# A change to a kernel

A Trainium2 kernel in Tile for eight cores. Each change is traced through the code before it is run; then its result is given, and at the end why.

## The inputs

From the reference program:

~~~python
D_MODEL = 2048
BATCH = 1
SEQ = 256
DEPTH = 1
MIX_WIDTH = D_MODEL
POOL_WIDTH = D_MODEL // 2
POOL_WINDOWS = (2, 4, 8, 16)
N_POOL_GROUPS = len(POOL_WINDOWS)
POOL_GROUP_DIM = POOL_WIDTH // N_POOL_GROUPS
HGRN_WIDTH = MIX_WIDTH - POOL_WIDTH
HGRN_EXPAND = 128
HGRN_HEADS = HGRN_WIDTH // HGRN_EXPAND
HGRN_HEAD_I = HGRN_WIDTH // HGRN_HEADS
HGRN_QK = HGRN_HEADS * HGRN_EXPAND
IN_WIDTH = POOL_WIDTH + 2 * HGRN_QK + 2 * HGRN_WIDTH
CHUNK = 64
D_FF = 5632
N_MOD = 9
EPS = 1e-6
kernel_name = "hybrid_pool_hgrn2_macaron_adaln"
_drawn_inputs = setup_float32
def setup_float32(seed: int = 0) -> dict:
    key = jax.random.key(0)
    ks = jax.random.split(key, 20)
    L, D = DEPTH, D_MODEL
    nrm = jax.random.normal
    return {
        "x": nrm(ks[0], (BATCH, SEQ, D), jnp.float32),
        "c": nrm(ks[1], (BATCH, D), jnp.float32),
        "w_ada": nrm(ks[2], (L, D, N_MOD * D), jnp.float32) * (0.5 * D ** -0.5),
        "b_ada": nrm(ks[3], (L, N_MOD * D), jnp.float32) * 0.01,
        "norm1_w": 1.0 + 0.02 * nrm(ks[4], (L, D), jnp.float32),
        "ffn1_gate": nrm(ks[5], (L, D, D_FF), jnp.float32) * D ** -0.5,
        "ffn1_up": nrm(ks[6], (L, D, D_FF), jnp.float32) * D ** -0.5,
        "ffn1_down": nrm(ks[7], (L, D_FF, D), jnp.float32) * D_FF ** -0.5,
        "norm2_w": 1.0 + 0.02 * nrm(ks[8], (L, D), jnp.float32),
        "w_in": nrm(ks[9], (L, D, IN_WIDTH), jnp.float32) * D ** -0.5,
        "pool_w": nrm(ks[10], (L, N_POOL_GROUPS, POOL_GROUP_DIM, POOL_GROUP_DIM), jnp.float32) * POOL_GROUP_DIM ** -0.5,
        "pool_scale": 1.0 + 0.1 * nrm(ks[11], (L, POOL_WIDTH), jnp.float32),
        "lb_logits": 0.1 * nrm(ks[12], (L + 1, HGRN_QK), jnp.float32),
        "gnorm_w": 1.0 + 0.02 * nrm(ks[13], (L, HGRN_HEAD_I), jnp.float32),
        "w_out": nrm(ks[14], (L, MIX_WIDTH, D), jnp.float32) * MIX_WIDTH ** -0.5,
        "norm3_w": 1.0 + 0.02 * nrm(ks[15], (L, D), jnp.float32),
        "ffn2_gate": nrm(ks[16], (L, D, D_FF), jnp.float32) * D ** -0.5,
        "ffn2_up": nrm(ks[17], (L, D, D_FF), jnp.float32) * D ** -0.5,
        "ffn2_down": nrm(ks[18], (L, D_FF, D), jnp.float32) * D_FF ** -0.5,
        "final_norm_w": 1.0 + 0.02 * nrm(ks[19], (D,), jnp.float32),
    }
def setup_float32(seed=0):
    import zlib
    import numpy as np
    out = dict(_drawn_inputs(seed))
    spreads = {}
    factors = {'b_ada': 5.355,
     'norm1_w': 8.0,
     'norm2_w': 8.0,
     'pool_scale': 9.099,
     'lb_logits': 8.0,
     'gnorm_w': 27.175,
     'norm3_w': 31.44,
     'final_norm_w': 25.599}
    for name, (base, spread) in spreads.items():
        noise = np.random.default_rng([zlib.crc32(name.encode()), seed]).standard_normal(out[name].shape)
        drawn = base * np.exp(spread * noise) if base else spread * noise
        out[name] = __import__('jax').numpy.asarray(drawn.astype(out[name].dtype))
    for name, factor in factors.items():
        out[name] = (out[name] * factor).astype(out[name].dtype)
    return out
def setup_inputs():
    return {k: jnp.asarray(v).astype(jnp.bfloat16) for k, v in setup_float32(0).items()}
~~~

## The kernel

This version passes the check below. Parts that the changes do not touch are left out, as marked.

~~~python
from contextlib import ExitStack
import numpy as np
import ml_dtypes
import concourse.bass as bass
import concourse.tile as tile
from concourse import mybir
BF = mybir.dt.bfloat16
F32 = mybir.dt.float32
AF = mybir.ActivationFunctionType
OP = mybir.AluOpType
AX = mybir.AxisListType
G = [list(range(8))]
D = 2048
EPS = 1e-6
WINDOWS = (2, 4, 8, 16)
LO_LEVELS = (16, 8, 4, 2, 1)
MESH = ("core_a", "core_b", "hbm")
def input_shard_spec():
    return {
        "ffn1_gate": (None, None, MESH),
        "ffn1_up": (None, None, MESH),
        "ffn1_down": (None, MESH, None),
        "ffn2_gate": (None, None, MESH),
        "ffn2_up": (None, None, MESH),
        "ffn2_down": (None, MESH, None),
    }
def _pool_table():
    t = np.arange(256)
    out = np.zeros((4, 256, 256), np.float32)
    for g, w in enumerate(WINDOWS):
        s = t[:, None]
        m = (s <= t[None, :]) & (s > t[None, :] - w)
        out[g] = m / np.minimum(t + 1, w)[None, :]
        out[g] -= np.eye(256)
    return out.astype(ml_dtypes.bfloat16)
def _mask_table():
    p = np.arange(128) % 32
    t = np.arange(32)
    m = np.zeros((128, 6, 32), np.float32)
    for l, b in enumerate(LO_LEVELS):
        same = (p[:, None] // (2 * b)) == (t[None, :] // (2 * b))
        m[:, l] = same & ((p[:, None] % (2 * b)) < b) & ((t[None, :] % (2 * b)) >= b)
    m[:, 5] = p[:, None] == t[None, :]
    return m.astype(ml_dtypes.bfloat16), (np.arange(128)[:, None] // 32 == np.arange(128)[None, :] // 32).astype(ml_dtypes.bfloat16)
def _decay_table():
    cols = []
# ... lines 47 to 55 left out
    for t in range(128):
        v = np.zeros(128, np.float32)
        v[t + 1:] = 1
        cols.append(v)
    for t in range(128):
        v = np.zeros(128, np.float32)
        v[:t + 1] = 1
        cols.append(v)
    return np.stack(cols, 1).astype(ml_dtypes.bfloat16)
def kernel(tc, ins, outs):
    nc = tc.nc
    pid = nc.partition_id()
    t_ident = nc.inline_tensor(np.eye(128, dtype=ml_dtypes.bfloat16), name="c_ident")
    t_pool = nc.inline_tensor(_pool_table(), name="c_pool")
    masks = _mask_table()
    t_mask = nc.inline_tensor(masks[0], name="c_mask")
    t_bmask = nc.inline_tensor(masks[1], name="c_bmask")
    t_decay = nc.inline_tensor(_decay_table(), name="c_decay")
    issued = []
    def load(out, in_, cost):
        d = nc.sync.dma_start(out=out, in_=in_)
        total = cost
        for prev, pc in reversed(issued):
            if total >= 3.3:
                tc.add_manual_dep(
# ... lines 81 to 87 left out
    with tc.sbuf_pool(name="one", bufs=1) as one, tc.sbuf_pool(name="rot", bufs=2) as rot, \
# ... lines 89 to 91 left out
        def S(shape, dt, name):
            return one.tile(shape, dt, name=name)
# ... lines 94 to 97 left out
        def L(shape, dt, name):
            return cur[0].tile(shape, dt, name=name)
        def next_stage(name):
            stage.close()
            cur[0] = stage.enter_context(tc.sbuf_pool(name=name, bufs=1, reuse_waits="tile"))
        ident = S([128, 128], BF, "ident")
# ... lines 104 to 110 left out
        for T in range(2):
# ... lines 112 to 118 left out
        bmask = S([128, 128], BF, "bmask")
        ptab = S([128, 2, 256], BF, "ptab")
        decay = S([128, 1152], BF, "decay")
        xo = L([128, 2, 256], BF, "xo")
        def late_smalls():
            sy = nc.sync.dma_start
            sy(out=xo[:], in_=x_in[:, bass.ds(pid * 256, 256)].rearrange("(a p) d -> p a d", p=128))
            sy(out=smb[0:2, :], in_=own(ins["norm2_w"][0]))
            sy(out=smb[2:4, :], in_=own(ins["norm3_w"][0]))
            sy(out=smb[4:6, :], in_=own(ins["final_norm_w"]))
            sy(out=smb[6:7, :], in_=ins["gnorm_w"][:, :])
            sy(out=smb[7:9, :], in_=ins["lb_logits"][:, bass.ds(pid * 128, 128)])
            sy(out=smb[9:11, :], in_=ins["pool_scale"][0, bass.ds((pid // 2) * 256, 256)].rearrange("(a b) -> a b", b=128))
            sy(out=mask[:], in_=t_mask[:, :, :])
            sy(out=bmask[:], in_=t_bmask[:, :])
            sy(out=ptab[:], in_=t_pool[bass.ds(pid // 2, 1), :, :].rearrange("o (a p) t -> p (o a) t", p=128))
            sy(out=decay[:], in_=t_decay[:, :])
        idle = S([128, 512], BF, "idle")
        nc.gpsimd.memset(idle[:], 0.0)
        def keep_clock(n):
            ps = pmm.tile([128, 512], F32, name="mm")
            for _ in range(n):
                nc.tensor.matmul(ps[:], lhsT=idle[:, 0:128], rhs=idle[:], start=True, stop=True)
        ones = S([128, 128], BF, "ones")
        nc.vector.memset(ones[:], 1.0)
# ... lines 144 to 149 left out
        wd = S([128, 6, D], BF, "wd")
        nc.gpsimd.memset(wd[0:64, 5, :], 0.0)
        xT = S([128, 2, 256], F32, "xT")
        send = [S([128, 8, 256], BF, f"send{T}") for T in range(2)]
        rb = [S([128, 8, 256], BF, f"rb{T}") for T in range(2)]
        ub = [S([128, 8, 260], BF, f"ub{T}") for T in range(2)]
        ub2 = [S([128, 8, 260], BF, f"ub2{T}") for T in range(2)]
        um = [S([128, 260], BF, f"um{T}") for T in range(2)]
        for T in range(2):
            nc.vector.memset(um[T][:], 0.0)
        mrecv = S([128, 8, 4], F32, "mrecv")
        ssrecv = [S([128, 8, 1], F32, f"ssrecv{i}") for i in range(4)]
        mod = S([128, 9, 2], F32, "mod")
        table = nc.scalar.preload_act_table_set
        table("natural_log_exp_and_others")
        cols = S([128, 47], F32, "cols")
        cact = S([128, 16], BF, "cact")
        w_ada = ins["w_ada"][0]
        def ada_load(j):
            w = adap.tile([128, 16, 256], BF, name="wada")
            src = w_ada[:, bass.ds(pid * 256 + j * D, 256)].rearrange("(k p) f -> p k f", p=128)
            for h in range(2):
                load(w[:, 8 * h:8 * h + 8, :], src[:, 8 * h:8 * h + 8, :], 1.6)
            return w
        def ada_mm(j, w):
            ps = pmm.tile([128, 512], F32, name="mm")
            for c in range(2):
                for k in range(16):
                    nc.tensor.matmul(ps[:, c:c + 1], lhsT=w[:, k, 128 * c:128 * c + 128], rhs=cact[:, k:k + 1],
                                     start=k == 0, stop=k == 15)
            for c in range(2):
                b = 16 + 9 * c + j
                nc.vector.tensor_add(out=mod[:, j, c:c + 1], in0=ps[:, c:c + 1], in1=cols[:, b:b + 1])
        wa = [ada_load(1), ada_load(0)]
        pst = pmm.tile([128, 1024], BF, name="mm")
# ... lines 185 to 193 left out
        pst = pmm.tile([128, 1024], BF, name="mm")
        nc.tensor.transpose(pst[:, 0:20], sma[:], ident[0:20, 0:20])
        nc.vector.tensor_copy(out=cols[:, 16:36], in_=pst[:, 0:20])
        def rstd(out, ms, scale):
            nc.scalar.activation(out=out, in_=ms, func=AF.Ln, scale=scale, bias=epsc[:])
            return nc.scalar.activation(out=out, in_=out, func=AF.Exp, scale=-0.5)
        ss0 = L([128, 2], F32, "ss0")
        xnT = L([128, 16, 256], BF, "xnT")
        for T in range(2):
# ... lines 203 to 207 left out
            for q in range(2):
                ps = pgu.tile([128, 8, 128], BF, name="gu")
                for k in range(8):
                    kt = 8 * q + k
                    nc.tensor.transpose(ps[:, k, :], xt[:, T, 128 * kt:128 * kt + 128], ident[:])
                eng = nc.scalar.copy if T + q == 2 else nc.vector.tensor_copy
                eng(out=xnT[:, 8 * q:8 * q + 8, 128 * T:128 * T + 128], in_=ps[:])
        def load_gu(w, gname, uname):
            for e in range(8):
                ks = slice(2 * e, 2 * e + 2)
                for gi, nm in enumerate((gname, uname)):
                    src = ins[nm][0].rearrange("(k p) f -> p k f", p=128)
                    load(w[:, ks, 704 * gi:704 * gi + 704], src[:, ks, :], 1.1)
        def load_down(nm):
            src = ins[nm][0]
            for k in (4, 3, 2, 1, 0):
                load(wd[:, k, :], src[64 + 128 * k:192 + 128 * k, :], 1.6)
            load(wd[64:128, 5, :], src[0:64, :], 0.8)
        def coll(n, shared):
            return tc.collective(replica_groups=G, shared_outs=[s[:] for s in shared], sems=n)
        def gather(cc, i, out, in_, pat="R p f -> S p R f"):
            inc = cc.remote_dma_broadcast_einops(out, in_, remote_sem=cc.sems[i], repeat=pat)
            cc.wait_inc(cc.sems[i], inc, acquire=[out])
        def a2a(cc, i, T):
            inc = cc.remote_dma_broadcast_einops(rb[T][:], send[T][:], remote_sem=cc.sems[i], rearrange="R p S f -> S p R f")
            cc.wait_inc(cc.sems[i], inc, acquire=[rb[T][:]])
        wo = S([128, 3, D], BF, "wo")
        pw = S([128, 256], BF, "pw")
        def tok(T):
            return slice(128 * T, 128 * T + 128)
        def act_in(buf, T, kt, n=128):
            o = 130 * (kt % 2)
            return buf[T][:, kt // 2, o:o + n]
        def reduce_half(T, gate):
            t1 = rot.tile([128, 4, 256], BF, name="t1")
            nc.vector.tensor_add(out=t1[:], in0=rb[T][:, 0:4, :], in1=rb[T][:, 4:8, :])
            yield
            t2 = rot.tile([128, 2, 256], BF, name="t2")
            nc.vector.tensor_add(out=t2[:], in0=t1[:, 0:2, :], in1=t1[:, 2:4, :])
            yield
            t3 = rot.tile([128, 2, 128], F32, name="t3")
            nc.vector.tensor_add(out=t3[:].rearrange("p c t -> p (c t)"), in0=t2[:, 0, :], in1=t2[:, 1, :])
            yield
            for c in range(2):
                nc.vector.scalar_tensor_tensor(out=xT[:, c, tok(T)], in0=t3[:, c, :], scalar=gate[:, c:c + 1],
                                               in1=xT[:, c, tok(T)], op0=OP.mult, op1=OP.add)
        def next_input(cc, i, T, amul, buf):
            for c in range(2):
                nc.vector.tensor_scalar_mul(out=um[T][:, 130 * c:130 * c + 128], in0=xT[:, c, tok(T)], scalar1=amul[:, c:c + 1])
            gather(cc, i, buf[T][:], um[T][:])
        def squares(T):
            sq = rot.tile([128, 2, 128], BF, name="sq")
            nc.scalar.activation(out=sq[:], in_=xT[:, :, tok(T)], func=AF.Square)
            return sq
        def sumsq(sq):
            pss = pmm.tile([128, 512], F32, name="mm")
            for c in range(2):
                nc.tensor.matmul(pss[:, 0:1], lhsT=sq[:, c, :], rhs=ones[:, 0:1], start=c == 0, stop=c == 1)
            return pss
        def next_ss(cc, i, sq, recv):
            pss = sumsq(sq)
            so = rot.tile([128, 1], F32, name="so")
            nc.scalar.copy(out=so[:], in_=pss[:, 0:1])
            gather(cc, i, recv[:], so[:])
        def tok_rstd(src, out):
            nc.vector.tensor_reduce(out=out, in_=src, axis=AX.X, op=OP.add)
            return rstd(out, out, 1.0 / D)
        def bcast_rows(rc, name):
            ps = pmm.tile([128, 512], F32, name="mm")
            dg = rot.tile([128, 128], F32, name="dg")
            nc.vector.tensor_scalar_mul(out=dg[:], in0=identf[:], scalar1=rc)
            nc.tensor.matmul(ps[:, 0:128], lhsT=onesf[:], rhs=dg[:], start=True, stop=True)
            o = S([128, 128], F32, name)
            nc.scalar.copy(out=o[:], in_=ps[:, 0:128])
            return o
        def run(gen, n=99):
            for _ in range(n):
                if next(gen, gen) is gen:
                    return
        half_g = S([128, 2, 2], F32, "half_g")
        amul = S([128, 3, 2], F32, "amul")
        def down(T, engs):
            for q in range(4):
                ps = pgu.tile([128, 2, 2, 128], F32, name="gu")
                n = 0
                for r in range(2):
                    for c in range(2):
                        kt = 2 * (2 * q + r) + c
                        for k in (4, 3, 2, 1, 0, 5):
                            nc.tensor.matmul(ps[:, r, c, :], lhsT=wd[:, k, 128 * kt:128 * kt + 128], rhs=act[:, k, tok(T)],
                                             start=n == 0, stop=n == 23, skip_group_check=True)
                            n += 1
                eng = nc.vector.tensor_copy if engs[q] == "v" else nc.scalar.copy
                eng(out=send[T][:, 2 * q:2 * q + 2, :], in_=ps[:].rearrange("p r c t -> p r (c t)"))
                yield
        shift_cols = um[0][:].rearrange("p (c t) -> p c t", c=2)[:, :, 128]
        with coll(7, [mrecv] + rb + ub + ssrecv[0:2]) as cc:
            ada_mm(0, wa[1])
            keep_clock(5)
            msend = S([128, 4], F32, "msend")
            nc.vector.scalar_tensor_tensor(out=msend[:, 0:2], in0=mod[:, 1, :], scalar=1.0, in1=cols[:, 34:36],
                                           op0=OP.add, op1=OP.mult)
            nc.vector.tensor_copy(out=msend[:, 2:4], in_=mod[:, 0, :])
            gather(cc, 0, mrecv[:], msend[:])
# ... lines 312 to 321 left out
            def silu(**kw):
                nc.scalar.activation(func=AF.Silu, **kw)
            def evac1(i, ps):
                if i == 5:
                    silu(out=sg1[64:128, 4, :], in_=ps[0:64, 0, :])
                    held.append(ps)
                    return
                lo = i - 1 if i else 5
                silu(out=sg1[0:64, i, :], in_=ps[64:128, 0, :])
                silu(out=sg1[64:128, lo, :], in_=ps[0:64, 0, :])
                nc.vector.tensor_mul(out=act[:, i, :], in0=ps[:, 1, :], in1=sg1[:, i, :])
                if i == 0:
                    nc.vector.tensor_mul(out=act[64:128, 5, :], in0=held[0][64:128, 0, :], in1=sg1[64:128, 5, :])
            tiles = [pgu.tile([128, 2, 256], F32, name="gu") for _ in range(6)]
            def mm1(i, kt, st, sp):
                if i < 5:
                    for h in range(2):
                        nc.tensor.matmul(tiles[i][:, h, :], lhsT=gu1[:, kt, 768 * h + 128 * i:768 * h + 128 * i + 128],
                                         rhs=xnT[:, kt, :], start=st and h == 0, stop=sp and h == 1, skip_group_check=True)
                else:
                    nc.tensor.matmul(tiles[i][:, 0, :], lhsT=gu1[:, kt, 640:768], rhs=xnT[:, kt, :],
                                     start=st, stop=sp, skip_group_check=True)
# ... lines 344 to 346 left out
            for n, i in enumerate((5, 4, 3, 2, 1, 0)):
# ... lines 348 to 350 left out
                if n == 2:
                    pst2 = pmm.tile([128, 1024], BF, name="mm")
                    nc.tensor.transpose(pst2[:, 0:11], smb[:], ident[0:11, 0:11])
                    nc.vector.tensor_copy(out=cols[:, 36:47], in_=pst2[:, 0:11])
                    pso = pmm.tile([128, 2, 256], BF, name="mm")
# ... lines 356 to 381 left out
            nc.vector.tensor_scalar_mul(out=half_g[:, 0, :], in0=mod[:, 2, :], scalar1=0.5)
            dn = down(1, "vsss")
            run(dn, 1)
            ada_mm(4, wa[1])
            nc.vector.scalar_tensor_tensor(out=amul[:, 1, :], in0=mod[:, 4, :], scalar=1.0, in1=cols[:, 36:38],
                                           op0=OP.add, op1=OP.mult)
            ada_mm(3, wa[2])
            nc.vector.tensor_copy(out=shift_cols, in_=mod[:, 3, :])
            run(dn, 1)
            run(reduce_half(0, half_g[:, 0, :]))
            next_input(cc, 3, 0, amul[:, 1, :], ub)
            sq = squares(0)
            run(dn, 1)
            next_ss(cc, 4, sq, ssrecv[0])
            run(dn)
            a2a(cc, 2, 1)
            keep_clock(4)
            next_stage("mixer")
            AT = [L([128, 128], BF, f"AT{T}") for T in range(2)]
# ... lines 401 to 403 left out
            def z_mm(T, *slots):
                n = 129 - T
                if T not in za:
                    za[T] = pgu.tile([128, 512], F32, name="gu")
                    zb[T] = pgu.tile([128, 512], F32, name="gu")
# ... lines 409 to 424 left out
            def bias_cols(ps, i):
                nc.vector.tensor_copy(out=bia[:, i:i + 2], in_=ps[:, 0:260].rearrange("p (c t) -> p c t", c=2)[:, :, 128])
                nc.vector.tensor_scalar_mul(out=nbi[:, i:i + 2], in0=bia[:, i:i + 2], scalar1=-1.0)
            def two(ap):
                return ap.rearrange("p (c t) -> p c t", c=2)
            def wide(T, ps, name):
                z = L([128, 2, 128], F32, f"{name}{T}")
                nc.vector.tensor_mul(out=z[:], in0=two(ps[:, 0:260])[:, :, 0:128],
                                     in1=rb2[T][:].unsqueeze(1).broadcast_to([128, 2, 128]))
                return z
            yq, yk, gg, zpt, vt, kkq, E = {}, {}, {}, {}, {}, {}, {}
            yp, yh, eg, vbs = {}, {}, {}, {}
            def chain(T):
# ... lines 438 to 452 left out
                plf = pmm.tile([128, 1024], BF, name="mm")
# ... lines 454 to 464 left out
                for h in range(2):
                    dps = pgu.tile([128, 512], F32, name="gu")
# ... lines 467 to 481 left out
                pd = pgu.tile([128, 512], F32, name="gu")
# ... lines 483 to 513 left out
                po_ = pgu.tile([128, 512], F32, name="gu")
# ... lines 515 to 523 left out
                psn = pmm.tile([128, 512], F32, name="mm")
# ... lines 525 to 531 left out
            def others(T):
                z = wide(T, zb[T], "zgv")
                e = eg[T] = L([128, 128], F32, f"eg{T}")
                nc.scalar.activation(out=e[:], in_=z[:, 0, :], func=AF.Exp, scale=-1.0, bias=nbi[:, 2:3])
                nc.scalar.activation(out=e[:], in_=e[:], func=AF.Ln, bias=1.0)
                nc.scalar.activation(out=e[:], in_=e[:], func=AF.Exp, scale=-1.0)
                vb = vbs[T] = L([128, 128], BF, f"vb{T}")
                nc.vector.tensor_scalar_add(out=vb[:], in0=z[:, 1, :], scalar1=bia[:, 3:4])
                yield
                pv = pmm.tile([128, 1024], BF, name="mm")
                nc.tensor.transpose(pv[:, 0:128], vb[:], ident[:])
                gg[T] = L([128, 128], BF, f"gg{T}")
                nc.vector.scalar_tensor_tensor(out=gg[T][:], in0=z[:, 0, :], scalar=bia[:, 2:3], in1=e[:], op0=OP.add, op1=OP.mult)
                vt[T] = L([128, 128], BF, f"vt{T}")
                nc.vector.tensor_copy(out=vt[T][:], in_=pv[:, 0:128])
            def pool(T):
                zpt[T] = L([128, 128], BF, f"zpt{T}")
                nc.scalar.mul(out=zpt[T][:], in_=zb[T][:, 260:388], mul=rc2[:, T:T + 1])
                yield
                pp = pmm.tile([128, 512], F32, name="mm")
                for s in range(T + 1):
                    nc.tensor.matmul(pp[:, 0:128], lhsT=zpt[s][:], rhs=ptab[:, s, tok(T)], start=s == 0, stop=s == T)
                pl = vbs[T]
                nc.scalar.copy(out=pl[:], in_=pp[:, 0:128])
                yield
                py = pmm.tile([128, 2, 128], F32, name="mm")
                for h in range(2):
                    nc.tensor.matmul(py[:, h, :], lhsT=pw[:, 128 * h:128 * h + 128], rhs=pl[:], start=h == 0, stop=h == 1,
                                     skip_group_check=True)
                yp[T] = L([128, 2, 128], BF, f"yp{T}")
                for h in range(2):
                    nc.scalar.mul(out=yp[T][:, h, :], in_=py[:, h, :], mul=cols[:, 45 + h:46 + h])
            wops = {}
            def w_out_mm(T, part, engs=""):
                for q in range(4):
                    if part == 0:
                        wops[T, q] = pgu.tile([128, 2, 2, 128], F32, name="gu")
                    ps = wops[T, q]
                    for k, y in ((0, yp[T][:, 0, :]), (1, yp[T][:, 1, :])) if part == 0 else ((2, yh[T][:]),):
                        for r in range(2):
                            for c in range(2):
                                kt = 2 * (2 * q + r) + c
                                nc.tensor.matmul(ps[:, r, c, :], lhsT=wo[:, k, 128 * kt:128 * kt + 128], rhs=y,
                                                 start=k == 0 and r + c == 0, stop=k == 2 and r + c == 2, skip_group_check=True)
                    if part == 1:
                        eng = nc.vector.tensor_copy if engs[q] == "v" else nc.scalar.copy
                        eng(out=send[T][:, 2 * q:2 * q + 2, :], in_=ps[:].rearrange("p r c t -> p r (c t)"))
            def row_scale(T):
                tok_rstd(ssrecv[T][:].rearrange("p r o -> p o r"), rc2[:, T:T + 1])
                rb2[T] = bcast_rows(rc2[:, T:T + 1], f"rb2{T}")
# ... lines 582 to 595 left out
            sq = squares(1)
            next_ss(cc, 6, sq, ssrecv[1])
            run(cA, 1)
            bias_cols(zb[0], 2)
            oA = others(0)
            run(oA, 1)
        with coll(6, rb + ub2 + ssrecv[2:4]) as cc:
            wa = [ada_load(5), ada_load(7), ada_load(6)]
            load_gu(gu2, "ffn2_gate", "ffn2_up")
            run(cA, 1)
            run(oA)
            run(cA, 1)
# ... lines 608 to 631 left out
            run(oB)
            run(cB, 1)
            z_mm(1, 4)
            run(cB, 1)
            pB = pool(1)
            run(pB, 1)
            ada_mm(5, wa[0])
            run(cB, 1)
            run(pB, 1)
            ada_mm(7, wa[1])
            nc.vector.scalar_tensor_tensor(out=amul[:, 2, :], in0=mod[:, 7, :], scalar=1.0, in1=cols[:, 38:40],
                                           op0=OP.add, op1=OP.mult)
            ada_mm(6, wa[2])
            nc.vector.tensor_copy(out=shift_cols, in_=mod[:, 6, :])
            run(reduce_half(0, mod[:, 5, :]))
            run(cB)
            run(pB)
            next_input(cc, 2, 0, amul[:, 2, :], ub2)
            sq = squares(0)
            w_out_mm(1, 0)
            next_ss(cc, 3, sq, ssrecv[2])
            w_out_mm(1, 1, "ssss")
            a2a(cc, 1, 1)
            keep_clock(6)
            G_, U_ = (lambda i: 128 * i), (lambda i: 768 + 128 * i)
            MIX = 640
            banksA = [[G_(3), U_(3), MIX], [G_(2), U_(2), U_(4)], [G_(1), U_(1), G_(4)], [G_(0), U_(0)]]
            banksB = [[MIX, G_(4), U_(4)], [G_(3), U_(3), G_(2), U_(2)], [G_(1), U_(1), G_(0), U_(0)]]
            pa = [pgu.tile([128, 512], F32, name="gu") for _ in banksA]
            pb = []
            def gu_mm(T, kt, bs):
                w, n = (130, 129) if T == 0 else (128, 128)
                for b in bs:
                    units = (banksA, banksB)[T][b]
                    for j, o in enumerate(units):
                        nc.tensor.matmul((pa, pb)[T][b][:, w * j:w * j + n], lhsT=gu2[:, kt, o:o + 128],
                                         rhs=act_in(ub2, T, kt, n), start=kt == 0 and j == 0,
                                         stop=kt == 15 and j == len(units) - 1, skip_group_check=True)
            for kt in range(11):
                gu_mm(0, kt, range(4))
            rc3 = S([128, 2], F32, "rc3")
            rb3 = {}
            def row_scale3(T):
                tok_rstd(ssrecv[2 + T][:].rearrange("p r o -> p o r"), rc3[:, T:T + 1])
                rb3[T] = bcast_rows(rc3[:, T:T + 1], f"rb3{T}")
            row_scale3(0)
            run(reduce_half(1, mod[:, 5, :]))
            next_input(cc, 4, 1, amul[:, 2, :], ub2)
            next_ss(cc, 5, squares(1), ssrecv[3])
            for kt in range(11, 16):
                gu_mm(0, kt, range(4))
        next_stage("ffn2")
        load_down("ffn2_down")
        wa8 = ada_load(8)
        b3 = L([128, 11], F32, "b3")
        sg2 = L([128, 6, 256], BF, "sg")
        gmix = L([128, 256], F32, "gmix")
        def evac_mix(T, ps):
            nc.vector.tensor_mul(out=gmix[:, tok(T)], in0=ps, in1=rb3[T][:])
            silu(out=sg2[64:128, 4, tok(T)], in_=gmix[0:64, tok(T)], bias=b3[0:64, 10:11])
        def evac2(i, T, pair):
            lo = i - 1 if i else 5
            gf = rot.tile([128, 2, 128], F32, name="gf")
            if isinstance(pair, tuple):
                for h in range(2):
                    nc.vector.tensor_mul(out=gf[:, h, :], in0=pair[h], in1=rb3[T][:])
            else:
                nc.vector.tensor_mul(out=gf[:], in0=pair, in1=rb3[T][:].unsqueeze(1).broadcast_to([128, 2, 128]))
            bg = b3[:, 2 * i:2 * i + 1]
            silu(out=sg2[0:64, i, tok(T)], in_=gf[64:128, 0, :], bias=bg[64:128, :])
            silu(out=sg2[64:128, lo, tok(T)], in_=gf[0:64, 0, :], bias=bg[0:64, :])
            yield
            nc.vector.scalar_tensor_tensor(out=act[:, i, tok(T)], in0=gf[:, 1, :], scalar=b3[:, 2 * i + 1:2 * i + 2],
                                           in1=sg2[:, i, tok(T)], op0=OP.add, op1=OP.mult)
            if i == 0:
                nc.vector.scalar_tensor_tensor(out=act[64:128, 5, tok(T)], in0=gmix[64:128, tok(T)], scalar=b3[64:128, 10:11],
                                               in1=sg2[64:128, 5, tok(T)], op0=OP.add, op1=OP.mult)
        def evac_all(T, gens):
            prev = None
            for g in gens:
                run(g, 1)
                if prev is not None:
                    run(prev)
                prev = g
            run(prev)
        row_scale3(1)
        table("silu_and_others")
        blk = lambda b, n: pa[b][:, 130 * n:130 * n + 128]
        bcol = lambda b, n: pa[b][:, 0:130 * n].rearrange("p (n t) -> p n t", t=130)[:, :, 128]
        nc.vector.tensor_copy(out=b3[:, 10:11], in_=pa[0][:, 388:389])
        nc.vector.tensor_copy(out=b3[:, 9:10], in_=pa[1][:, 388:389])
        nc.vector.tensor_copy(out=b3[:, 8:9], in_=pa[2][:, 388:389])
        evac_mix(0, blk(0, 2))
        nc.vector.tensor_copy(out=b3[:, 6:8], in_=bcol(0, 2))
        nc.vector.tensor_copy(out=b3[:, 4:6], in_=bcol(1, 2))
        nc.vector.tensor_copy(out=b3[:, 2:4], in_=bcol(2, 2))
        nc.vector.tensor_copy(out=b3[:, 0:2], in_=bcol(3, 2))
        evac_all(0, [evac2(4, 0, (blk(2, 2), blk(1, 2)))] +
                 [evac2(i, 0, two(pa[3 - i][:, 0:260])[:, :, 0:128]) for i in (3, 2, 1, 0)])
        for b in range(3):
            pb.append(pgu.tile([128, 512], F32, name="gu"))
            for kt in range(16):
                gu_mm(1, kt, (b,))
        dnA = down(0, "ssss")
        gens = []
        for b in range(3):
            q4 = pb[b][:].rearrange("p (n t) -> p n t", n=4)
            if b == 0:
                evac_mix(1, q4[:, 0, :])
                gens.append(evac2(4, 1, q4[:, 1:3, :]))
            else:
                i = 5 - 2 * b
                gens.append(evac2(i, 1, q4[:, 0:2, :]))
                gens.append(evac2(i - 1, 1, q4[:, 2:4, :]))
        evac_all(1, gens)
        table("natural_log_exp_and_others")
        rc4 = S([128, 3], F32, "rc4")
        of = L([128, 3, 8, 256], BF, "of")
        def quarter(t, i):
            return t[:].rearrange("p r t -> p (r t)")[:, 1024 * i:1024 * i + 1024].rearrange("p (r t) -> p r t", r=8)
        ranges = ((0, 128, send[0][:], rb[0][:], ub[0], um[0]),
                  (128, 64, quarter(send[1], 0), quarter(rb[1], 0), ub[1], um[1]),
                  (192, 64, quarter(send[1], 1), quarter(rb[1], 1), ub2[0], um[0]))
        def down64(i, engs):
            t0, n, snd = ranges[i][0:3]
            for q in range(2):
                ps = pgu.tile([128, 4, 2, 64], F32, name="gu")
                for m in range(8):
                    kt = 8 * q + m
                    for k in (4, 3, 2, 1, 0, 5):
                        nc.tensor.matmul(ps[:, m // 2, m % 2, :], lhsT=wd[:, k, 128 * kt:128 * kt + 128], rhs=act[:, k, t0:t0 + n],
                                         start=m == 0 and k == 4, stop=m == 7 and k == 5, skip_group_check=True)
                eng = nc.vector.tensor_copy if engs[q] == "v" else nc.scalar.copy
                eng(out=snd[:, 4 * q:4 * q + 4, :], in_=ps[:].rearrange("p r c t -> p r (c t)"))
                yield
        with coll(6, rb + ub + [ub2[0]]) as cc:
            def exchange(i):
                snd, rcv = ranges[i][2:4]
                inc = cc.remote_dma_broadcast_einops(rcv, snd, remote_sem=cc.sems[i], rearrange="R p S f -> S p R f")
                cc.wait_inc(cc.sems[i], inc, acquire=[rcv])
            def finish(i):
                t0, n, _, rcv, dst, msg = ranges[i]
                t1 = rot.tile([128, 4, 256], BF, name="t1")[:, :, 0:2 * n]
                nc.vector.tensor_add(out=t1, in0=rcv[:, 0:4, :], in1=rcv[:, 4:8, :])
                t2 = rot.tile([128, 2, 256], BF, name="t2")[:, :, 0:2 * n]
                nc.vector.tensor_add(out=t2, in0=t1[:, 0:2, :], in1=t1[:, 2:4, :])
                t3 = rot.tile([128, 2, 128], F32, name="t3")[:, :, 0:n]
                nc.vector.tensor_add(out=t3, in0=t2[:, 0, :].rearrange("p (c t) -> p c t", c=2),
                                     in1=t2[:, 1, :].rearrange("p (c t) -> p c t", c=2))
                us = []
                for c in range(2):
                    x = xT[:, c, t0:t0 + n]
                    nc.vector.scalar_tensor_tensor(out=x, in0=t3[:, c, :], scalar=half_g[:, 1, c:c + 1], in1=x,
                                                   op0=OP.mult, op1=OP.add)
                    u = rot.tile([128, 128], BF, name="u")[:, 0:n]
                    nc.vector.tensor_scalar_mul(out=u, in0=x, scalar1=cols[:, 40 + c:41 + c])
                    us.append(u)
                sq = rot.tile([128, 2, 128], BF, name="sq")[:, :, 0:n]
                nc.scalar.activation(out=sq, in_=xT[:, :, t0:t0 + n], func=AF.Square)
                yield
                pt = pgu.tile([128, 256], BF, name="gu")
                for c in range(2):
                    nc.tensor.transpose(pt[0:n, 128 * c:128 * c + 128], us[c], ident[:])
                nc.vector.tensor_copy(out=msg[0:n, 0:256], in_=pt[0:n, :])
                pss = pmm.tile([128, 512], F32, name="mm")
                for c in range(2):
                    nc.tensor.matmul(pss[0:n, 0:1], lhsT=sq[:, c, :], rhs=ones[:, 0:1], start=c == 0, stop=c == 1)
                nc.scalar.copy(out=msg[0:n, 256:258].bitcast(F32), in_=pss[0:n, 0:1])
                gather(cc, 3 + i, dst[0:n].bitcast(F32), msg[0:n, :].bitcast(F32))
            def store(i):
                t0, n, _, _, dst, _ = ranges[i]
                ssg = S([128, 8], F32, f"ssg{i}")
                nc.vector.tensor_copy(out=ssg[0:n, :], in_=dst[0:n].bitcast(F32)[:, :, 128])
                r = rc4[0:n, i:i + 1]
                nc.vector.tensor_reduce(out=r, in_=ssg[0:n, :], axis=AX.X, op=OP.add)
                nc.scalar.activation(out=r, in_=r, func=AF.Ln, scale=1.0 / D, bias=epsc[0:n, :])
                nc.scalar.activation(out=r, in_=r, func=AF.Exp, scale=-0.5)
                nc.vector.tensor_scalar_mul(out=of[0:n, i, 0:5, :], in0=dst[0:n, 0:5, 0:256], scalar1=r)
                nc.scalar.mul(out=of[0:n, i, 5:8, :], in_=dst[0:n, 5:8, 0:256], mul=r)
                nc.sync.dma_start(out=outs[0][0, t0:t0 + n, :], in_=of[0:n, i].rearrange("p r d -> p (r d)"))
            run(dnA)
            exchange(0)
            d1, d2 = down64(1, "ss"), down64(2, "vs")
            run(d1, 1)
            ada_mm(8, wa8)
            nc.vector.tensor_scalar_mul(out=half_g[:, 1, :], in0=mod[:, 8, :], scalar1=0.5)
            run(d1)
            exchange(1)
# ... lines 820 to 833 left out
~~~

## The check

Each version is built for the chip and then run in the instruction-level simulator with its race detector on. The run must end, and the outputs must be finite and agree with the reference within bounds. A version can fail by a data race, a semaphore race, a deadlock, NaN or inf, wrong values, a read of memory that it has not written, or a refusal by the build. The simulator fills memory that was never written with NaN and refuses most reads of bytes that still belong to an earlier tile. Tile gives a tile its slot at its first write; tiles of one tag take their slots in the order in which the code first writes them, while other ready work may be reordered; a deadlock over slots is found when the kernel is built.

## Change 1, to the kernel above

~~~diff
--- before.py
+++ after.py
@@ -61,7 +61,7 @@
         v = np.zeros(128, np.float32)
         v[:t + 1] = 1
         cols.append(v)
-    return np.stack(cols, 1).astype(ml_dtypes.bfloat16)
+    return np.stack(cols, 1).astype(np.uint8)
 def kernel(tc, ins, outs):
     nc = tc.nc
     pid = nc.partition_id()
@@ -119,6 +119,7 @@
         bmask = S([128, 128], BF, "bmask")
         ptab = S([128, 2, 256], BF, "ptab")
         decay = S([128, 1152], BF, "decay")
+        decay8 = L([128, 1152], mybir.dt.uint8, "decay8")
         xo = L([128, 2, 256], BF, "xo")
         def late_smalls():
             sy = nc.sync.dma_start
@@ -132,7 +133,8 @@
             sy(out=mask[:], in_=t_mask[:, :, :])
             sy(out=bmask[:], in_=t_bmask[:, :])
             sy(out=ptab[:], in_=t_pool[bass.ds(pid // 2, 1), :, :].rearrange("o (a p) t -> p (o a) t", p=128))
-            sy(out=decay[:], in_=t_decay[:, :])
+            sy(out=decay8[:], in_=t_decay[:, :])
+            nc.gpsimd.tensor_copy(out=decay[:], in_=decay8[:])
         idle = S([128, 512], BF, "idle")
         nc.gpsimd.memset(idle[:], 0.0)
         def keep_clock(n):
@@ -212,8 +214,8 @@
                     nc.tensor.transpose(ps[:, k, :], xt[:, T, 128 * kt:128 * kt + 128], ident[:])
                 eng = nc.scalar.copy if T + q == 2 else nc.vector.tensor_copy
                 eng(out=xnT[:, 8 * q:8 * q + 8, 128 * T:128 * T + 128], in_=ps[:])
-        def load_gu(w, gname, uname):
-            for e in range(8):
+        def load_gu(w, gname, uname, e0=0, e1=8):
+            for e in range(e0, e1):
                 ks = slice(2 * e, 2 * e + 2)
                 for gi, nm in enumerate((gname, uname)):
                     src = ins[nm][0].rearrange("(k p) f -> p k f", p=128)
@@ -248,9 +250,16 @@
             t3 = rot.tile([128, 2, 128], F32, name="t3")
             nc.vector.tensor_add(out=t3[:].rearrange("p c t -> p (c t)"), in0=t2[:, 0, :], in1=t2[:, 1, :])
             yield
+            add_residual(t3[:], tok(T), gate)
+        def add_residual(total, ts, gate):
             for c in range(2):
-                nc.vector.scalar_tensor_tensor(out=xT[:, c, tok(T)], in0=t3[:, c, :], scalar=gate[:, c:c + 1],
-                                               in1=xT[:, c, tok(T)], op0=OP.mult, op1=OP.add)
+                nc.vector.scalar_tensor_tensor(out=xT[:, c, ts], in0=total[:, c, :], scalar=gate[:, c:c + 1],
+                                               in1=xT[:, c, ts], op0=OP.mult, op1=OP.add)
+        def pe_reduce(parts, n):
+            ps = pmm.tile([128, 512], F32, name="mm")
+            for r in range(8):
+                nc.tensor.matmul(ps[:, 0:2 * n], lhsT=ident[:], rhs=parts[:, r, :], start=r == 0, stop=r == 7)
+            return ps[:, 0:2 * n].rearrange("p (c t) -> p c t", c=2)
         def next_input(cc, i, T, amul, buf):
             for c in range(2):
                 nc.vector.tensor_scalar_mul(out=um[T][:, 130 * c:130 * c + 128], in0=xT[:, c, tok(T)], scalar1=amul[:, c:c + 1])
@@ -300,7 +309,7 @@
                 eng = nc.vector.tensor_copy if engs[q] == "v" else nc.scalar.copy
                 eng(out=send[T][:, 2 * q:2 * q + 2, :], in_=ps[:].rearrange("p r c t -> p r (c t)"))
                 yield
-        shift_cols = um[0][:].rearrange("p (c t) -> p c t", c=2)[:, :, 128]
+        shift_cols = [m[:].rearrange("p (c t) -> p c t", c=2)[:, :, 128] for m in um]
         with coll(7, [mrecv] + rb + ub + ssrecv[0:2]) as cc:
             ada_mm(0, wa[1])
             keep_clock(5)
@@ -386,9 +395,9 @@
             nc.vector.scalar_tensor_tensor(out=amul[:, 1, :], in0=mod[:, 4, :], scalar=1.0, in1=cols[:, 36:38],
                                            op0=OP.add, op1=OP.mult)
             ada_mm(3, wa[2])
-            nc.vector.tensor_copy(out=shift_cols, in_=mod[:, 3, :])
+            nc.vector.tensor_copy(out=shift_cols[0], in_=mod[:, 3, :])
             run(dn, 1)
-            run(reduce_half(0, half_g[:, 0, :]))
+            add_residual(pe_reduce(rb[0], 128), tok(0), half_g[:, 0, :])
             next_input(cc, 3, 0, amul[:, 1, :], ub)
             sq = squares(0)
             run(dn, 1)
@@ -600,8 +609,10 @@
             oA = others(0)
             run(oA, 1)
         with coll(6, rb + ub2 + ssrecv[2:4]) as cc:
-            wa = [ada_load(5), ada_load(7), ada_load(6)]
-            load_gu(gu2, "ffn2_gate", "ffn2_up")
+            wa = [ada_load(5), ada_load(7)]
+            load_gu(gu2, "ffn2_gate", "ffn2_up", 0, 3)
+            wa.append(ada_load(6))
+            load_gu(gu2, "ffn2_gate", "ffn2_up", 3, 8)
             run(cA, 1)
             run(oA)
             run(cA, 1)
@@ -636,50 +647,51 @@
             pB = pool(1)
             run(pB, 1)
             ada_mm(5, wa[0])
-            run(cB, 1)
-            run(pB, 1)
             ada_mm(7, wa[1])
             nc.vector.scalar_tensor_tensor(out=amul[:, 2, :], in0=mod[:, 7, :], scalar=1.0, in1=cols[:, 38:40],
                                            op0=OP.add, op1=OP.mult)
-            ada_mm(6, wa[2])
-            nc.vector.tensor_copy(out=shift_cols, in_=mod[:, 6, :])
-            run(reduce_half(0, mod[:, 5, :]))
+            add_residual(pe_reduce(rb[0], 128), tok(0), mod[:, 5, :])
+            next_input(cc, 2, 0, amul[:, 2, :], ub2)
+            sq = squares(0)
+            run(cB, 1)
+            run(pB, 1)
             run(cB)
             run(pB)
-            next_input(cc, 2, 0, amul[:, 2, :], ub2)
-            sq = squares(0)
+            next_ss(cc, 3, sq, ssrecv[2])
             w_out_mm(1, 0)
-            next_ss(cc, 3, sq, ssrecv[2])
-            w_out_mm(1, 1, "ssss")
+            w_out_mm(1, 1, "vsvs")
             a2a(cc, 1, 1)
-            keep_clock(6)
             G_, U_ = (lambda i: 128 * i), (lambda i: 768 + 128 * i)
             MIX = 640
-            banksA = [[G_(3), U_(3), MIX], [G_(2), U_(2), U_(4)], [G_(1), U_(1), G_(4)], [G_(0), U_(0)]]
-            banksB = [[MIX, G_(4), U_(4)], [G_(3), U_(3), G_(2), U_(2)], [G_(1), U_(1), G_(0), U_(0)]]
+            banksA = [[MIX, G_(4), U_(4)], [G_(3), U_(3), G_(2), U_(2)], [G_(1), U_(1), G_(0), U_(0)]]
+            banksB = [[MIX, G_(4), U_(4)], [G_(3), U_(3), G_(2)], [U_(2), G_(1), U_(1)], [G_(0), U_(0)]]
             pa = [pgu.tile([128, 512], F32, name="gu") for _ in banksA]
             pb = []
             def gu_mm(T, kt, bs):
-                w, n = (130, 129) if T == 0 else (128, 128)
+                w, n = (128, 128) if T == 0 else (130, 129)
                 for b in bs:
                     units = (banksA, banksB)[T][b]
                     for j, o in enumerate(units):
                         nc.tensor.matmul((pa, pb)[T][b][:, w * j:w * j + n], lhsT=gu2[:, kt, o:o + 128],
                                          rhs=act_in(ub2, T, kt, n), start=kt == 0 and j == 0,
                                          stop=kt == 15 and j == len(units) - 1, skip_group_check=True)
-            for kt in range(11):
-                gu_mm(0, kt, range(4))
             rc3 = S([128, 2], F32, "rc3")
             rb3 = {}
             def row_scale3(T):
                 tok_rstd(ssrecv[2 + T][:].rearrange("p r o -> p o r"), rc3[:, T:T + 1])
                 rb3[T] = bcast_rows(rc3[:, T:T + 1], f"rb3{T}")
+            for kt in range(4):
+                gu_mm(0, kt, range(3))
             row_scale3(0)
+            ada_mm(6, wa[2])
+            nc.vector.tensor_copy(out=shift_cols[1], in_=mod[:, 6, :])
+            for kt in range(4, 9):
+                gu_mm(0, kt, range(3))
             run(reduce_half(1, mod[:, 5, :]))
             next_input(cc, 4, 1, amul[:, 2, :], ub2)
             next_ss(cc, 5, squares(1), ssrecv[3])
-            for kt in range(11, 16):
-                gu_mm(0, kt, range(4))
+            for kt in range(9, 16):
+                gu_mm(0, kt, range(3))
         next_stage("ffn2")
         load_down("ffn2_down")
         wa8 = ada_load(8)
@@ -714,36 +726,47 @@
                     run(prev)
                 prev = g
             run(prev)
-        row_scale3(1)
-        table("silu_and_others")
-        blk = lambda b, n: pa[b][:, 130 * n:130 * n + 128]
-        bcol = lambda b, n: pa[b][:, 0:130 * n].rearrange("p (n t) -> p n t", t=130)[:, :, 128]
-        nc.vector.tensor_copy(out=b3[:, 10:11], in_=pa[0][:, 388:389])
-        nc.vector.tensor_copy(out=b3[:, 9:10], in_=pa[1][:, 388:389])
-        nc.vector.tensor_copy(out=b3[:, 8:9], in_=pa[2][:, 388:389])
-        evac_mix(0, blk(0, 2))
-        nc.vector.tensor_copy(out=b3[:, 6:8], in_=bcol(0, 2))
-        nc.vector.tensor_copy(out=b3[:, 4:6], in_=bcol(1, 2))
-        nc.vector.tensor_copy(out=b3[:, 2:4], in_=bcol(2, 2))
-        nc.vector.tensor_copy(out=b3[:, 0:2], in_=bcol(3, 2))
-        evac_all(0, [evac2(4, 0, (blk(2, 2), blk(1, 2)))] +
-                 [evac2(i, 0, two(pa[3 - i][:, 0:260])[:, :, 0:128]) for i in (3, 2, 1, 0)])
-        for b in range(3):
+        where = {o: (b, j) for b, units in enumerate(banksA) for j, o in enumerate(units)}
+        whereB = {o: (b, j) for b, units in enumerate(banksB) for j, o in enumerate(units)}
+        def block(T, o):
+            b, j = (where, whereB)[T][o]
+            w = 128 + 2 * T
+            return (pa, pb)[T][b][:, w * j:w * j + 128]
+        def bias_col(col, o):
+            b, j = whereB[o]
+            nc.vector.tensor_copy(out=b3[:, col:col + 1], in_=pb[b][:, 130 * j + 128:130 * j + 129])
+        def pair(T, i):
+            (b, j), (b2, j2) = [(where, whereB)[T][o] for o in (G_(i), U_(i))]
+            if b != b2:
+                return block(T, G_(i)), block(T, U_(i))
+            assert j2 == j + 1
+            w = 128 + 2 * T
+            return (pa, pb)[T][b][:, w * j:w * j + 2 * w].rearrange("p (n t) -> p n t", n=2)[:, :, 0:128]
+        pending = []
+        def units(*ids):
+            for i in ids:
+                if i == "mix":
+                    bias_col(10, MIX)
+                    for T in range(2):
+                        evac_mix(T, block(T, MIX))
+                    continue
+                bias_col(2 * i, G_(i))
+                bias_col(2 * i + 1, U_(i))
+                for T in range(2):
+                    g = evac2(i, T, pair(T, i))
+                    run(g, 1)
+                    if pending:
+                        run(pending.pop())
+                    pending.append(g)
+        for b, ids in enumerate((("mix", 4), (3,), (2, 1), (0,))):
             pb.append(pgu.tile([128, 512], F32, name="gu"))
             for kt in range(16):
                 gu_mm(1, kt, (b,))
-        dnA = down(0, "ssss")
-        gens = []
-        for b in range(3):
-            q4 = pb[b][:].rearrange("p (n t) -> p n t", n=4)
             if b == 0:
-                evac_mix(1, q4[:, 0, :])
-                gens.append(evac2(4, 1, q4[:, 1:3, :]))
-            else:
-                i = 5 - 2 * b
-                gens.append(evac2(i, 1, q4[:, 0:2, :]))
-                gens.append(evac2(i - 1, 1, q4[:, 2:4, :]))
-        evac_all(1, gens)
+                row_scale3(1)
+                table("silu_and_others")
+            units(*ids)
+        run(pending.pop())
         table("natural_log_exp_and_others")
         rc4 = S([128, 3], F32, "rc4")
         of = L([128, 3, 8, 256], BF, "of")
@@ -752,6 +775,22 @@
         ranges = ((0, 128, send[0][:], rb[0][:], ub[0], um[0]),
                   (128, 64, quarter(send[1], 0), quarter(rb[1], 0), ub[1], um[1]),
                   (192, 64, quarter(send[1], 1), quarter(rb[1], 1), ub2[0], um[0]))
+        def down_late():
+            tiles = []
+            for ks in ((4, 3, 2, 1), (0, 5)):
+                for q in range(4):
+                    if ks[0] == 4:
+                        tiles.append(pgu.tile([128, 2, 2, 128], F32, name="gu"))
+                    ps = tiles[q]
+                    for r in range(2):
+                        for c in range(2):
+                            kt = 2 * (2 * q + r) + c
+                            for k in ks:
+                                nc.tensor.matmul(ps[:, r, c, :], lhsT=wd[:, k, 128 * kt:128 * kt + 128], rhs=act[:, k, 0:128],
+                                                 start=k == 4 and r + c == 0, stop=k == 5 and r + c == 2, skip_group_check=True)
+                    if ks[0] == 0:
+                        nc.scalar.copy(out=send[0][:, 2 * q:2 * q + 2, :], in_=ps[:].rearrange("p r c t -> p r (c t)"))
+            yield
         def down64(i, engs):
             t0, n, snd = ranges[i][0:3]
             for q in range(2):
@@ -771,20 +810,21 @@
                 cc.wait_inc(cc.sems[i], inc, acquire=[rcv])
             def finish(i):
                 t0, n, _, rcv, dst, msg = ranges[i]
-                t1 = rot.tile([128, 4, 256], BF, name="t1")[:, :, 0:2 * n]
-                nc.vector.tensor_add(out=t1, in0=rcv[:, 0:4, :], in1=rcv[:, 4:8, :])
-                t2 = rot.tile([128, 2, 256], BF, name="t2")[:, :, 0:2 * n]
-                nc.vector.tensor_add(out=t2, in0=t1[:, 0:2, :], in1=t1[:, 2:4, :])
-                t3 = rot.tile([128, 2, 128], F32, name="t3")[:, :, 0:n]
-                nc.vector.tensor_add(out=t3, in0=t2[:, 0, :].rearrange("p (c t) -> p c t", c=2),
-                                     in1=t2[:, 1, :].rearrange("p (c t) -> p c t", c=2))
+                if i == 2:
+                    t3 = pe_reduce(rcv, n)
+                else:
+                    t1 = rot.tile([128, 4, 256], BF, name="t1")[:, :, 0:2 * n]
+                    nc.vector.tensor_add(out=t1, in0=rcv[:, 0:4, :], in1=rcv[:, 4:8, :])
+                    t2 = rot.tile([128, 2, 256], BF, name="t2")[:, :, 0:2 * n]
+                    nc.vector.tensor_add(out=t2, in0=t1[:, 0:2, :], in1=t1[:, 2:4, :])
+                    t3 = rot.tile([128, 2, 128], F32, name="t3")[:, :, 0:n]
+                    nc.vector.tensor_add(out=t3, in0=t2[:, 0, :].rearrange("p (c t) -> p c t", c=2),
+                                         in1=t2[:, 1, :].rearrange("p (c t) -> p c t", c=2))
+                add_residual(t3, slice(t0, t0 + n), half_g[:, 1, :])
                 us = []
                 for c in range(2):
-                    x = xT[:, c, t0:t0 + n]
-                    nc.vector.scalar_tensor_tensor(out=x, in0=t3[:, c, :], scalar=half_g[:, 1, c:c + 1], in1=x,
-                                                   op0=OP.mult, op1=OP.add)
-                    u = rot.tile([128, 128], BF, name="u")[:, 0:n]
-                    nc.vector.tensor_scalar_mul(out=u, in0=x, scalar1=cols[:, 40 + c:41 + c])
+                    u = L([128, n], BF, f"u{i}{c}")[:]
+                    nc.vector.tensor_scalar_mul(out=u, in0=xT[:, c, t0:t0 + n], scalar1=cols[:, 40 + c:41 + c])
                     us.append(u)
                 sq = rot.tile([128, 2, 128], BF, name="sq")[:, :, 0:n]
                 nc.scalar.activation(out=sq, in_=xT[:, :, t0:t0 + n], func=AF.Square)
@@ -809,7 +849,7 @@
                 nc.vector.tensor_scalar_mul(out=of[0:n, i, 0:5, :], in0=dst[0:n, 0:5, 0:256], scalar1=r)
                 nc.scalar.mul(out=of[0:n, i, 5:8, :], in_=dst[0:n, 5:8, 0:256], mul=r)
                 nc.sync.dma_start(out=outs[0][0, t0:t0 + n, :], in_=of[0:n, i].rearrange("p r d -> p (r d)"))
-            run(dnA)
+            run(down_late())
             exchange(0)
             d1, d2 = down64(1, "ss"), down64(2, "vs")
             run(d1, 1)
~~~

### Trace

1. Hunks in order.
 - `_decay_table` returns uint8; new stage tile `decay8` (1152 B per partition); sync DMA into it, GpSimd copy into `decay`.
 - `load_gu` takes `e0, e1`.
 - `add_residual` split out; `pe_reduce`: eight identity matmuls into one "mm" bank.
 - `shift_cols` becomes a list over `um[0]`, `um[1]`.
 - First exchange: `reduce_half(0)` becomes `pe_reduce(rb[0], 128)`.
 - Second exchange: `ada_load(6)` moved between weight loads; residual and `next_input` moved ahead of the last `cB`/`pB` steps; evacuation engines "vsvs"; `keep_clock(6)` gone.
 - `banksA` has 3 banks, `banksB` 4; the bias column moves from T=0 to T=1; `ada_mm(6)` sits between gate/up matmuls.
 - Evacuation rewritten with `units`, `pair`, `bias_col`.
 - `down_late` splits the down product in two passes over k.
 - `finish(2)` uses `pe_reduce`; `u` becomes stage tiles `u{i}{c}`.

2. Does `decay` keep its values? The two printed loops give only 0 and 1, exact in uint8 and in bf16. The lines that build the first 896 columns are left out, so their values cannot be judged. The DMA moves uint8 to uint8, so no cast falls on the sync queue. `nc.gpsimd.tensor_copy(out=decay[:], in_=decay8[:])` has SBUF on both sides, which GpSimd can reach. `decay8` is first written in `late_smalls`, beside `xo`, another tile of the same stage. The closing of the stage treats both alike.

3. `pe_reduce` at n=128: `parts[:, r, :]` is [128,256] bf16 and `ps[:, 0:256]` is 1024 B of a 2048 B bank. r=0 has `start`, r=1 to 6 accumulate, r=7 has `stop`. No other group opens in that bank, because the whole tile is its own. The sum is taken in fp32, finer than the bf16 tree. In `add_residual` the PSUM value is `in0` and `in1` is `xT` in SBUF. The Trainium skill's page on PSUM allows one PSUM tensor input per VectorE instruction, and the gate is a pointer scalar. At n=64, `quarter(rb[1], 1)` gives [128,8,128], so 128 columns split into 2×64 as `down64` packed them with "(c t)".

4. Could the "mm" slots lock up after the move? The new order is `ada_mm(5)`, `ada_mm(7)`, `pe_reduce`, then `cB`, `pB`, then `sumsq`. `pe_reduce` is released by `add_residual`, which needs `rb[0]`, `mod[:, 5, :]` and `xT`. `ada_mm(5)` precedes it, and the first a2a was issued in left-out lines before this point. None of these needs a later "mm" tile. `chain` is left out in part, but a tile it might hold across this point leaves a slot cycling through independent tiles if the pool has two slots; the pool line is not printed.

5. Does the moved `ada_load(6)` starve anything? `load_gu(..., 0, 3)` fills kt 0 to 5. `gu_mm(0, kt, ...)` for kt 0 to 3 stands before `ada_mm(6, wa[2])`, and kt 4 to 8 after it. If load 6 has to wait for a slot, it waits for an earlier `ada_mm`, which needs neither it nor later weights. The manual dependencies in `load` are partly left out; they point back to earlier loads on the printed lines. No cycle.

6. Who writes the bias column? `nc.vector.tensor_copy(out=shift_cols[1], in_=mod[:, 6, :])` writes `um[1]` columns 128 and 258 after `ada_mm(6)` and before `next_input(cc, 4, 1, ...)`. `um[1]` was zeroed whole at the start, so columns 129 and 259 are finite. The gather sends all 260 columns to `ub2[1]`. T=1 uses n=129: odd kt reads columns 130 to 258, within 260. `um[0]` still holds `mod[:, 3, :]` in column 128, but T=0 now reads n=128, so the stale column is never used. The earlier gather's read of `um[1]` precedes this write in tracked order, and the `tensor_scalar_mul` of `next_input` writes the same tile anyway. Closed by n=128.

7. Bank layouts. T=0, bank 1: four units at 0, 128, 256, 384, end 512, exactly one bank. T=1 with w=130: three units end at 2·130+129=389. Only the first matmul has `start`, so later units find cleared bits and overwrite. `stop` is on the last unit at kt=15.

8. `pair` by hand. i=4, T=1: G at (0,1), U at (0,2), columns 130:390, split into two of 130 and cut to 128; the unwritten 130th column is not read. i=2, T=1: G_(2) at (1,2), U_(2) at (2,0), different banks, so a tuple, which `evac2` takes through `isinstance(pair, tuple)`. It is evacuated after b=2, when both banks are complete. i=0, T=1: bank 3, columns 0:260. T=0, i=2: columns 256:512. `bias_col(2*i)` and `2*i+1` match `b3[:, 2 * i]` and `b3[:, 2 * i + 1]`; MIX keeps column 10.

9. Is every `sg2` half written before use? MIX writes the upper half of index 4; unit 4 writes lower 4 and upper 3; unit 0 writes lower 0 and upper 5. The second half of (4, T=0) runs after the first half of (4, T=1); (0, T=1) finishes at the last `run(pending.pop())`. At most two `gf` tiles live, matching `bufs=2` of `rot`.

10. "gu" slots: pa takes 3 and pb 4, seven in all. The pool depth is not printed; `tiles` holds six, which needs six slots. The seventh, pb[3], waits for pa[0]. The last readers of pa[0] are `evac_mix(0, ...)` and the `gf` multiply of `evac2(4, 0)`, before its yield. They need pb[0], `rb3[0]` and b3. All of that is traced before pb[3], so the slot is freed without pb[3]. No lock.

11. `row_scale3(1)` and the Silu table load come before the first `units`. `row_scale3(1)` reads `ssrecv[3]`, gathered in the closed exchange. It is not a shared output of the third one. `ub2[1]`, read by `gu_mm(1)`, is not in the third exchange's list either.

12. `down_late`: four banks, 16 matmuls each for k 4,3,2,1, then 8 each for 0,5. `start` is at k=4, r=c=0 and `stop` at k=5, r=c=1; partial sums stay in their own banks. The copies fill all eight `r` of `send[0]` before `exchange(0)`. The second pass needs `act[:, 5]`, written by unit 0.

13. `u{i}{c}`: n is 128, 64, 64, so 1024 B in total against 512 B of `rot` given back. With `decay8` the growth is small, and the total cannot be formed from the lines.

14. Weighing: no printed access was found unwritten, unordered or misplaced. The riskiest new access is the bias column read through `pb` at column 130·j+128, closed by the `shift_cols[1]` write ahead of `next_input(cc, 4, 1, ...)`. What remains open is the unseen part of the decay table and the space total. The forecast is a pass.

Verdict before the run: it passes the check (chance of passing: 80 in 100).

### Result

The version passed the check.

## Why change 1 passed

A near version read memory that it had not written, or went out of bounds:

~~~text
concourse.bass_interp.WorkerFailure: Worker process crashed during simulation: 1 (exit code 1), 3 (exit code 1), 4 (exit code 1), 5 (exit code 1), 6 (exit code 1), 7 (exit code 1), 8 (exit code 1)
Worker 1 raised RuntimeError: Attempt to read data for sbuf tensor sg_1910 (id: 130) accessed memory that's potentially conflicting with
- efq0_1040 (line 99, id: 70)
(The other workers' errors are in this exception's `raised`, and on stderr.)
~~~

From that version to this one:

~~~diff
--- before.py
+++ after.py
@@ -303,5 +303,5 @@
                     for c in range(2):
                         kt = 2 * (2 * q + r) + c
-                        for k in (3, 2, 4, 1, 0, 5):
+                        for k in (4, 3, 2, 1, 0, 5):
                             nc.tensor.matmul(ps[:, r, c, :], lhsT=wd[:, k, 128 * kt:128 * kt + 128], rhs=act[:, k, tok(T)],
                                              start=n == 0, stop=n == 23, skip_group_check=True)
@@ -665,5 +665,5 @@
             MIX = 640
             banksA = [[MIX, G_(4), U_(4)], [G_(3), U_(3), G_(2), U_(2)], [G_(1), U_(1), G_(0), U_(0)]]
-            banksB = [[G_(3), U_(3), MIX], [G_(2), U_(2), U_(4)], [G_(1), U_(1), G_(4)], [G_(0), U_(0)]]
+            banksB = [[MIX, G_(4), U_(4)], [G_(3), U_(3), G_(2)], [U_(2), G_(1), U_(1)], [G_(0), U_(0)]]
             pa = [pgu.tile([128, 512], F32, name="gu") for _ in banksA]
             pb = []
@@ -759,5 +759,5 @@
                         run(pending.pop())
                     pending.append(g)
-        for b, ids in enumerate((("mix", 3), (2,), (4, 1), (0,))):
+        for b, ids in enumerate((("mix", 4), (3,), (2, 1), (0,))):
             pb.append(pgu.tile([128, 512], F32, name="gu"))
             for kt in range(16):
@@ -778,7 +778,7 @@
         def down_late():
             tiles = []
-            for ks in ((3, 2, 4, 1), (0, 5)):
+            for ks in ((4, 3, 2, 1), (0, 5)):
                 for q in range(4):
-                    if ks[0] == 3:
+                    if ks[0] == 4:
                         tiles.append(pgu.tile([128, 2, 2, 128], F32, name="gu"))
                     ps = tiles[q]
@@ -788,5 +788,5 @@
                             for k in ks:
                                 nc.tensor.matmul(ps[:, r, c, :], lhsT=wd[:, k, 128 * kt:128 * kt + 128], rhs=act[:, k, 0:128],
-                                                 start=k == 3 and r + c == 0, stop=k == 5 and r + c == 2, skip_group_check=True)
+                                                 start=k == 4 and r + c == 0, stop=k == 5 and r + c == 2, skip_group_check=True)
                     if ks[0] == 0:
                         nc.scalar.copy(out=send[0][:, 2 * q:2 * q + 2, :], in_=ps[:].rearrange("p r c t -> p r (c t)"))
~~~

The easiest place to break is the half-tile chain in `sg2`. `evac2(i)` writes `sg2[0:64, i]` and, with `lo = i - 1 if i else 5`, `sg2[64:128, i - 1]`. Its second half then reads all 128 partitions of `sg2[:, i, tok(T)]`, so the upper half of index i must already come from unit i + 1, and for index 4 from `evac_mix`.

The order `(("mix", 4), (3,), (2, 1), (0,))` descends, and `pending` delays each read by one first half. Each upper half is therefore written first for both T, and unit 0 writes upper 5 itself.

The near version ran `(("mix", 3), (2,), (4, 1), (0,))`. There, unit 3's second half for T=0 runs inside the first trip, while `sg2[64:128, 3, ...]` is written only by unit 4 in the third. Its `banksB` puts unit 4 in the third trip, with U_(4) in the second bank and G_(4) in the third.

The message names `sg` as the tile read and bytes conflicting with `efq0`. Likely this is `sg2`, `L([128, 6, 256], BF, "sg")`, on bytes of an earlier stage's tile; the line creating `efq0` is left out. The rule that unwritten bytes may as a rule not be read under a new tile's name comes from the checker and its message; the order comes from the code.

On a chip. No chip run of this version is shown, and a pass in the simulator leaves that open.

The trace in hindsight. Step 9 decided it: it asks the right question and lists the writers for MIX, unit 4 and unit 0, but it never states that the units must run in descending order, and step 14 names the bias column as riskiest instead. Step 12 is false in "`act[:, 5]`, written by unit 0": unit 0 writes only `act[64:128, 5, tok(T)]`; no printed line writes the lower half, and `wd[0:64, 5, :]` is zero. Step 10's "needs six slots" is a guess, because the pool line and the order of the `tiles` matmuls are left out. Steps 2, 4, 5 and 13 also rest on left-out lines; the pass settles the table, the slots and the space for the build and simulator only. The other numbers recount correctly.

To carry over. When a change reorders units whose evacuation writes half of a neighbour's tile slice, list for every full-height read which unit writes each half and confirm that this unit runs earlier in the new order.
